# A change to a kernel

A Trainium2 kernel in raw Bass. Each change is traced through the code before it is run; then its result is given, and at the end why.

## The inputs

From the reference program:

~~~python
D_MODEL = 1024
BATCH = 1
SEQ = 512
DEPTH = 2
N_META = 16
BLOCK = 128
A_HEADS = 8
A_HEAD_DIM = 64
IDX_HEADS = 8
IDX_DIM = 64
TOPK_MAX = 256
N_BUCKETS = 32
MAX_DISTANCE = 128
B_HEADS = 4
B_QK_DIM = 128
B_V_DIM = 256
ROPE_BASE = 10000.0
C_HEADS = 16
C_HEAD_DIM = 64
D_FF = 2816
CONV_WIDTH = 3
EPS = 1e-6
A_Q = A_HEADS * A_HEAD_DIM
A_IQ = IDX_HEADS * IDX_DIM
B_QK = B_HEADS * B_QK_DIM
B_V = B_HEADS * B_V_DIM
EVEN_SPLITS = [A_Q, A_Q, A_Q, A_IQ, IDX_DIM, IDX_HEADS, B_QK, B_QK, B_V, B_V]
EVEN_IN = sum(EVEN_SPLITS)
EVEN_OUT = A_Q + B_V
C_W = C_HEADS * C_HEAD_DIM
ODD_IN = 3 * C_W
DEPTH_2 = 1
HEAD_DIM = 64
FOX_HEADS = 4
FOX_W = FOX_HEADS * HEAD_DIM
CONV_W = 256
CONV_K = 3
MLSTM_HEADS = 4
MLSTM_W = MLSTM_HEADS * HEAD_DIM
MLSTM_CHUNK = 64
SWA_Q_HEADS = 8
SWA_KV_HEADS = 2
SWA_W = SWA_Q_HEADS * HEAD_DIM
SWA_KV_W = SWA_KV_HEADS * HEAD_DIM
WINDOW = 128
Q_BLOCK = 128
REL_BUCKETS = 32
REL_MAX_DIST = 128
N_BRANCH = 4
IN_COLS = sum(SPLIT_SIZES)
def setup_inputs(seed=0):
    out = dict(first_inputs(seed))
    for name, value in second_inputs(seed + 1).items():
        if name != "x":
            out[name + "_2"] = value
    return out
def setup_inputs(seed=0):
    import zlib
    import numpy as np
    out = dict(_drawn_inputs(seed))
    spreads = {}
    factors = {'ffn_conv_b': 5.952,
     'fox_q_gain_2': 6.751,
     'fox_k_gain_2': 8.0,
     'mlstm_i_bias_2': 200.0,
     'mlstm_h_gain_2': 3.963,
     'swa_q_gain_2': 8.0,
     'swa_k_gain_2': 8.0,
     'swa_sinks_2': 171.665,
     'rel_bias_2': 2.968}
    for name, (base, spread) in spreads.items():
        noise = np.random.default_rng([zlib.crc32(name.encode()), seed]).standard_normal(out[name].shape)
        drawn = base * np.exp(spread * noise) if base else spread * noise
        out[name] = __import__('jax').numpy.asarray(drawn.astype(out[name].dtype))
    for name, factor in factors.items():
        out[name] = (out[name] * factor).astype(out[name].dtype)
    return out
~~~

## The kernel

This version passes the check below. Parts that the changes do not touch are left out, as marked.

~~~python
from contextlib import ExitStack, contextmanager
import numpy as np
import concourse.bass as bass
from concourse import mybir
F32 = mybir.dt.float32
F32R = mybir.dt.float32r
ALU = mybir.AluOpType
ACT = mybir.ActivationFunctionType
AX_X = mybir.AxisListType.X
P = 128
D = 1024
KB = D // P
META = 16
SEQ = 512
T1 = META + SEQ
# ... lines 16 to 18 left out
T2 = SEQ
DFF = 2816
FB = DFF // P
CHUNKS = [(0, 8), (8, 8), (16, 6)]
EPS = 1e-6
KEEP = 128
NEG = -1e30
CAP = 3.0e38
# ... lines 27 to 33 stand in the diff
    def enter(self, i, per):
        self.i, self.per, self.start = i, per, self.n
    def leave(self, trips):
        assert self.n - self.start == self.per, (self.n, self.start, self.per)
        self.n, self.i = self.start + self.per * trips, None
    def value(self):
        return self.n if self.i is None else self.i * self.per + self.n
# ... lines 41 to 45 left out
        self.sem, self.made, self.read = sem, Count(), {}
    def by(self, ins, k=1):
        ins.then_inc(self.sem, k)
        self.made.step(k)
    def reader(self, who):
        return self.read.setdefault(who, Count())
    def take(self, eng, who, k=1):
        eng.wait_ge(self.sem, self.reader(who).step(k))
    def last(self, eng):
        eng.wait_ge(self.sem, self.made.value())
class Stage:
    def __init__(self, name, first, units, trips=1):
        self.name, self.first, self.units, self.trips = name, first, units, trips
        self.advance = units // 4 if trips > 1 else 0
        assert trips == 1 or units % 4 == 0
        self.end = first + units * trips
def make_plan():
    plan, at = {}, 0
    def add(name, units, trips=1):
        nonlocal at
        plan[name] = Stage(name, at, units, trips)
        at += units * trips
    add("a_iq", 4), add("a_small", 1)
    add("a_v", 4), add("a_q", 4), add("a_k", 4)
    add("b_v0", 4), add("b_q0", 2), add("b_k0", 2), add("b_g0", 4)
    add("b_q1", 2), add("b_k1", 2), add("b_v1", 4)
    add("a_out", 8), add("b_g1", 4)
    add("b_out", 4, 2)
    for l in range(3):
        if l == 1:
            add("c_v", 8), add("c_qk", 16), add("c_out", 4, 2)
        if l == 2:
            add("f_v", 2), add("f_q", 2), add("f_k", 2), add("f_small", 1)
            add("woven", 28)
            for i in range(4):
                if i:
                    add(f"gates{i}", 8)
                add(f"outs{i}", 4)
            add("merge_out", 4, 2)
        for c, (_, n) in enumerate(CHUNKS):
            add(f"ffn{l}_up{c}", 4, n // 2)
            add(f"ffn{l}_down{c}", 4, 2)
    plan["total"] = at
# ... lines 89 to 95 stand in the diff
    for name, cols in (("g_mix0", 8), ("g_ffn0", 8), ("g_mix1", 8), ("g_ffn1", 8), ("g_final", 8), ("g_attn", 8),
                       ("g_ffn2", 8), ("gn", 8), ("conv0", 4 * FB), ("conv1", 4 * FB), ("conv2", 6), ("fq", 1),
                       ("fk", 1), ("sq", 1), ("sk", 1), ("mh", 2), ("rowbias", 1),
                       ("g_both", 8)):
        PARAMS[name] = (at, cols)
        at += cols
# ... lines 102 to 106 left out
def lay_extra():
    at = 0
    for name, cols in (("cap", 128), ("blockones", 128), ("stickstart", 544), ("rot", 128),
                       ("cos", 528), ("sin", 528), ("decay", 4 * 528), ("selneg", 512), ("onehot1", 384),
                       ("onehot2", 384), ("sele1", 256), ("sele2", 256), ("selu", 4)):
        EXTRA[name] = (at, cols)
        at += cols
# ... lines 114 to 119 left out
def program(nc, xT, w_all, params, consts, extra, sinks, relb1, relb2, scratch, out):
    ctx = ExitStack()
    with ctx:
        def sb(name, shape, dt=F32):
            return ctx.enter_context(nc.sbuf_tensor(name, shape, dt))
        def sem(name):
            return ctx.enter_context(nc.semaphore(name))
        def signal(name):
            return Signal(sem(name))
        ps = ctx.enter_context(nc.psum_tensor("ps", [P, 8, 512], F32))
        X = sb("X", [P, KB, T1])
        Hh, Hl = sb("Hh", [P, KB, 2 * HALF], F32R), sb("Hl", [P, KB, 2 * HALF], F32R)
        def normed(T):
            if T == T1:
                return [h.rearrange("p b (h n) -> p b h n", h=2)[:, :, :, 0:T1 // 2] for h in (Hh, Hl)]
            if T == T3:
                return [h[:, :, 0:T3] for h in (Hh, Hl)]
            return [h.rearrange("p b t -> p (b t)")[:, 0:KB * T2].rearrange("p (b t) -> p b t", t=T2) for h in (Hh, Hl)]
# ... lines 138 to 141 left out
            return x[:, b, h, c0 - h * (T1 // 2):c1 - h * (T1 // 2)]
        def norm_cols(ap, T):
            return ap.rearrange("p (h n) -> p h n", h=2) if T == T1 else ap
        YW = 10 * 512
# ... lines 146 to 152 stand in the diff
        eps = sb("eps", [P, 2])
        ARENA = 17040
        with nc.sbuf_tensor("arena_r", [P, ARENA], F32R) as arena_r:
            pass
        arena = sb("arena", [P, ARENA])
        def param(name, c=0, rows=P):
            a = PARAMS[name][0] + c
            return par[0:rows, a:a + 1]
# ... lines 161 to 164 left out
        class Cut:
            def __init__(self, at=0, arena=arena):
                self.at, self.arena = at, arena
                self.end = 2 * YW if arena is Yf else ARENA
            def __call__(self, words, rows=P, **dims):
                v = self.arena[0:rows, self.at:self.at + words]
                self.at += words
                assert self.at <= self.end, self.at
                if dims:
# ... lines 174 to 180 stand in the diff
        acc_free = [sem(f"acc_free{j}") for j in range(4)]
        x_landed = [sem(f"x_landed{q}") for q in range(4)]
        par_landed, cst_landed = sem("par_landed"), sem("cst_landed")
        dve = signal("dve_chain")
        acts = signal("act_chain")
        pool_zero = sem("pool_zero")
        h_ready = signal("h_ready")
        y_ready = signal("y_ready")
        sq_made, sq_used, rms_sum, rms_std = (signal(n) for n in ("sq_made", "sq_used", "rms_sum", "rms_std"))
        n_hi = signal("n_hi")
# ... lines 191 to 207 left out
        block = ctx.enter_context(nc.Block())
        @contextmanager
        def loop(eng, trips, counts):
            with eng.Fori(0, trips) as i:
# ... lines 212 to 214 left out
            for c, _ in counts:
# ... lines 216 to 220 left out
        def unit(stage, b, i=0):
            u = stage.first + b
            return u % 4, i * stage.advance + (u // 4 + 1)
        def acc(j, T):
            return ps[:, 2 * j:2 * j + 2, 0:T // 2] if T != T2 else ps[:, 2 * j, :]
        def cols(ap, T):
            return ap.rearrange("p (h n) -> p h n", h=2) if T != T2 else ap
# ... lines 228 to 246 stand in the diff
                    for part, (w, x) in enumerate(((wh, xh), (wh, xl), (wl, xh))):
                        for h, (c0, c1) in enumerate(spans(T, b)):
                            mm = pe.matmul(ps[:, 2 * j + h, 0:c1 - c0], w[:, j, k, :], moving(x, k, c0, c1),
                                           start=(k == 0 and part == 0), stop=(k == KB - 1 and part == 2))
                    if k == KB - 1:
# ... lines 252 to 264 stand in the diff
                    mm = pe.matmul(ps[:, bank + h, 0:c1 - c0], w[:, j, k, :], moving(x_, blk, c0, c1),
                                   start=(first and part == 0), stop=(last and part == 2))
            return mm
        def woven_group(pe, u, k, bank, before, x=None, last=KB - 1, T=T1):
            j, n = u % 4, u // 4 + 1
            if k == 0:
                pe.wait_ge(split_ready[j], n)
                pe.wait_ge(acc_free[before % 4], before // 4 + 1)
            mm = three_products(pe, bank, j, k, x if x else normed(T), k, k == 0, k == last, T)
            if k == last:
                mm.then_inc(unit_done[j], 1)
        def woven_evac(v, u, bank, dst, scale=1.0):
            v.wait_ge(unit_done[u % 4], u // 4 + 1)
            o, src, r = cols(dst, T1), ps[:, bank:bank + 2, 0:264], cols(rs_view(T1), T1)
            if scale == 1.0:
                ins = v.tensor_tensor(o, src, r, ALU.mult)
            else:
                ins = v.scalar_tensor_tensor(out=o, in0=src, scalar=scale, in1=r, op0=ALU.mult, op1=ALU.mult)
            ins.then_inc(acc_free[u % 4], 1)
        def woven_split(act, u):
            n = u // 4 + 1
            act.wait_ge(unit_done[u % 4], n)
            split_hi(act, u % 4, (n + 1) * 16)
        def pe_units(pe, stage, T, src=None, blocks=tuple(range(KB)), groups=None, only=None, start=0, ready=None):
            sh, sl = src if src else normed(T)
            def body(i):
                for b in (range(stage.units) if only is None else only):
                    j, n = unit(stage, b, i)
                    pe.wait_ge(split_ready[j], n)
                    if stage.first + b >= 4:
                        pe.wait_ge(acc_free[j], n - 1)
                    gs = groups(b) if groups else [(0, (sh, sl), list(enumerate(blocks)))]
                    for bank, (sh_, sl_), ks in gs:
                        for at, (k, blk) in enumerate(ks):
                            if ready is not None and b == 0:
                                pe.wait_ge(y_ready.sem, ready + k + 1)
                            for part, (w, x) in enumerate(((wh, sh_), (wh, sl_), (wl, sh_))):
# ... lines 302 to 305 left out
                    mm.then_inc(unit_done[j], 1)
            if stage.trips == 1:
                body(0)
            else:
                with pe.Fori(start, stage.trips) as i:
                    body(i)
        def rs_view(T):
            return Yf[:, KB * T1:KB * T1 + T] if T != T2 else arena[:, ARENA - T2:ARENA]
        def evac_units(v, stage, T, dst, scale=1.0, only=None):
            r = cols(rs_view(T), T)
            for b in (range(stage.units) if only is None else only):
                j, n = unit(stage, b)
                v.wait_ge(unit_done[j], n)
                o = cols(dst[:, b, :], T)
                if scale == 1.0:
                    ins = v.tensor_tensor(o, acc(j, T), r, ALU.mult)
                else:
                    ins = v.scalar_tensor_tensor(out=o, in0=acc(j, T), scalar=scale, in1=r, op0=ALU.mult,
                                                 op1=ALU.mult)
                ins.then_inc(acc_free[j], 1)
        def evac_trip(v, stage, i, dst, n):
            for b in range(n):
                j, k = unit(stage, b, i)
# ... lines 329 to 336 stand in the diff
                act.wait_ge(unit_done[j], n)
                split_hi(act, j, (n + 1) * 16)
        def split_trips(act, stage):
            with act.Fori(0, stage.trips) as i:
                split_after(act, stage, range(stage.units), i)
        def evac_act(act, stage, T, dst, func, only=None):
            for b in (range(stage.units) if only is None else only):
                j, n = unit(stage, b)
                act.wait_ge(acc_free[j], n)
                split_hi(act, j, (n + 1) * 16)
                sig["gate_act"].by(act.activation(dst[:, b, :], dst[:, b, :], func))
        def residual_units(v, stage, T, off):
            with v.Fori(0, stage.trips) as i:
                for b in range(stage.units):
                    residual_unit(v, stage, T, off, i, b)
        def residual_unit(v, stage, T, off, i, b):
            j, n = unit(stage, b, i)
            v.wait_ge(unit_done[j], n)
            x = X[:, bass.ds(i * 4 + b, 1), off:off + T]
            x = x.rearrange("p a (h n) -> p (a h) n", h=2) if T != T2 else x.rearrange("p a n -> p (a n)")
            v.tensor_tensor(x, acc(j, T), x, ALU.add).then_inc(acc_free[j], 1)
        YBLK = {T: (lambda part, T=T: part[:, 0:(KB if T == T1 else 10) * T].rearrange("p (b t) -> p b t", t=T))
                for T in (T1, T2)}
        def norm_views(T, both=False):
            cut = Cut()
            sq, total = cut(4 * T, a=4), cut(T)
            return (sq, total) + ((cut(4 * T, a=4), cut(T)) if both else ())
        def first_rs():
            return Yf[:, KB * T1:KB * T1 + T2]
        def rsqrt(act, done, dst, src, bias, scale):
# ... lines 367 to 374 stand in the diff
            if both:
                mm = pe.matmul(ps[:, 2 * j + 1, :], ones, views[3], start=True, stop=True)
# ... lines 377 to 399 stand in the diff
                ins = act.activation(views[0][:, b % 4], x, ACT.Square)
# ... lines 401 to 415 stand in the diff
            else:
                rsqrt(act, rms_std, cols(rs, T), acc(j, T), eps[:, 0:1], 1.0 / D)
            if then is not None:
                act.preload_act_table(then)
        def norm_dve(v, stage, T, off, gain, first, both=False):
# ... lines 421 to 427 stand in the diff
                    n_hi.take(v, "dve")
                    h_ready.by(v.scalar_tensor_tensor(out=xl[:, c], in0=norm_cols(X[:, c, off:off + T], T),
                                                      scalar=param(gain, c), in1=xh[:, c].bitcast(F32),
                                                      op0=ALU.mult, op1=ALU.subtract))
                    sq_made.take(v, "dve")
                    for sq, total in ((views[0], views[1]), (views[2], views[3]))[:1 + both] if both else (views,):
                        if c:
                            ins = v.tensor_tensor(total, total, sq[:, c % 4], ALU.add)
                        else:
                            ins = v.tensor_copy(total, sq[:, 0])
                        if both and total is views[1]:
                            dve.by(ins)
                    sq_used.by(ins)
                    sq_used.last(v)
            j, _ = unit(*first)
            rs = rs_view(T)
            if both:
                sig["rs_first"].take(v, "dve")
                dve.by(v.tensor_tensor(rs, ps[:, 2 * j + 1, :], first_rs(), ALU.mult))
                dve.last(v)
                sig["rs_mean"].by(v.tensor_tensor(rs, rs, first_rs(), ALU.mult))
# ... lines 449 to 457 stand in the diff
            return cut(2 * (T + 2), a=2), cut(2 * TU, a=2), cut(2 * TU, a=2), cut(2 * TU, a=2)
        def ffn_act(act, l):
            T, TU = FFN_T[l]
            gs, c1, sg, t = ffn_views(T, TU)
            conv = l < 2
            for c, (m0, n) in enumerate(CHUNKS):
# ... lines 464 to 467 left out
                with loop(act, n // 2, counts) as i:
                    split_after(act, st, range(2), i)
                    for mm in range(2):
                        if conv:
                            sig["g_conv"].take(act, "act")
                        else:
                            j, k = unit(st, mm, i)
                            act.wait_ge(acc_free[j], k)
                        sig["g_silu"].by(act.activation(sg[:, mm], c1[:, mm], ACT.Silu))
                    for mm in range(2):
                        j, k = unit(st, 2 + mm, i)
                        act.wait_ge(acc_free[j], k)
                        sig["prod_hi"].by(act.activation(
                            YBLK[TU](Yh)[:, bass.ds(i * 2 + mm, 1), :].rearrange("p a n -> p (a n)"), t[:, mm],
                            ACT.Copy))
                        split_hi(act, j, (k + 1) * 16)
                if c < 2:
                    split_trips(act, PLAN[f"ffn{l}_down{c}"])
                elif l == 2:
                    split_after(act, PLAN["ffn2_down2"], range(4))
        def ffn_dve(v, l, off):
# ... lines 489 to 492 left out
            rs = rs_view(T)
            for c, (m0, n) in enumerate(CHUNKS):
# ... lines 495 to 502 left out
                with loop(v, n // 2, counts) as i:
# ... lines 504 to 507 left out
                    for mm in range(2):
                        j, k = unit(st, mm, i)
                        v.wait_ge(unit_done[j], k)
# ... lines 511 to 523 left out
                    for mm in range(2):
# ... lines 525 to 528 left out
                        v.wait_ge(unit_done[j], k)
# ... lines 530 to 542 left out
        def ffn_pe(pe, l):
            T, TU = FFN_T[l]
            pe_first(pe, [(PLAN[f"ffn{l}_up0"], b) for b in range(4)], T)
            for c, (m0, n) in enumerate(CHUNKS):
                pe_units(pe, PLAN[f"ffn{l}_up{c}"], T, start=(c == 0))
                before = y_ready.reader("pe").value()
# ... lines 549 to 581 left out
        def turn_copy(eng, who, jobs, scale=1.0, between=None, base=6, first=0, centred=None):
# ... lines 583 to 604 left out
        def v_jobs(vT, V, T, nb):
            jobs = []
            for s in range(-(-T // P)):
                R = min(P, T - P * s)
# ... lines 609 to 618 left out
        def tables_store(act, tb):
            sig["v_made"].take(act, "act")
            act.activation(tb["vec"][0], ps[0:8, 6, 0:384], ACT.Copy)
            sig["v_copied"].by(act.activation(tb["vec"][1], ps[0:8, 7, 0:384], ACT.Copy))
            sig["v_copied"].last(act)
            for which in range(2):
                act.dma_start(scratch[which], tb["vec"][which]).then_inc(v_written, 16)
# ... lines 626 to 648 left out
        S_BANK, F_BANK, T_BANK, O_AT, M_AT_BANK = 0, 4, 2, 6, 7
        def both(bank):
            return ps[:, bank:bank + 2, :].rearrange("p a b -> p (a b)")
        def pairs_views(cut, tail, width=T1):
            L, PT = cut(4 * width, a=2, h=2), cut(2 * 640, h=2)
            D, small = tail(4 * P, a=2, h=2), tail(20)
            return dict(L=L, PT=PT, D=D, **pairs_small(small))
        def pairs_small(small):
            views = (small[:, 4 * a:4 * a + 4].rearrange("p (a h) -> p a h", a=2) for a in range(4))
# ... lines 658 to 660 left out
        def pairs_pe(pe, cases, p, done=0, fill=None):
            N = len(cases)
            for n in range(N + 3):
                if fill:
                    fill(n, 0)
                if 0 <= n - 3 < N:
                    m, c = n - 3, cases[n - 3]
                    R = c["R"]
# ... lines 669 to 677 left out
                if 0 <= n - 2 < N:
                    m, c = n - 2, cases[n - 2]
                    R = c["R"]
# ... lines 681 to 694 left out
        def pairs_act(act, cases, p, done=0, fill=None):
            N = len(cases)
            for n in range(N + 3):
# ... lines 698 to 709 left out
                if n < N:
                    c, a = cases[n], n % 2
                    R, K = c["R"], c["K"]
                    act.wait_ge(sig["p_logits"].sem, done + n + 1)
                    for hh in range(2):
# ... lines 715 to 717 left out
                        if c["sink"] is not None:
                            ins = act.activation(p["es"][:, a, hh:hh + 1], c["sink"][hh], ACT.Exp, scale=-1.0,
                                                 bias=p["nm"][0:R, a, hh:hh + 1])
# ... lines 721 to 723 left out
        def pairs_dve(v, cases, p, done=0, fill=None, between=None):
            N = len(cases)
            for n in range(N + 3):
# ... lines 727 to 733 left out
                if n < N:
                    c, a = cases[n], n % 2
                    R, K = c["R"], c["K"]
# ... lines 737 to 760 left out
        def dsa_views():
            cut = Cut()
            iq, ikk = cut(4 * T1, b=4), cut(T1)
            w = Cut()
            rq, rk = w(2 * T1, b=2), w(2 * T1, b=2)
            at = cut.at
            rvT = cut(4 * T1, b=4)
            hank = Cut(at)(2048)
            at = cut.at
            V = cut(5 * 512, t=5)
            w = Cut(at)
            onehot, vec = [w(384, rows=33) for _ in range(2)], [w(384, rows=8) for _ in range(2)]
            relu = Cut(at)(4 * 512, a=2, h=2)
            A = cut(1344)
            at = cut.at
            tail = Cut(YW + KB * T1, Yf)
            p = pairs_views(cut, tail, 640)
            w = Cut(at)
            vT, iwT = w(4 * T1, b=4), w(T1)[64:72]
            cap = tail(P)
            split = Cut(cut.at, arena_r)
            TBh, TBl, ident_r = split(2048), split(2048), split(P)
            cut = Cut(split.at)
            iwt, m8, rel = cut(32, t=4), cut(8), [cut(8, rows=33) for _ in range(2)]
            PTm = cut(2 * P, h=2)
            masks = [None]
            for i in range(1, 5):
                a = sum(P * x + META for x in range(1, i))
                masks.append(A[:, a:a + P * i + META])
            heads = lambda t: t.rearrange("p (h c) -> p h c", h=8)
            return dict(q=YBLK[T1](Yf[:, 0:YW])[:, 4:8], k=YBLK[T1](Yf[:, YW:2 * YW])[:, 4:8], iq=iq, ikk=ikk, rq=rq,
                        rk=rk, rvT=rvT, V=V, relu=relu, masks=masks, p=p, vT=vT, iwT=iwT, cap=cap, TBh=heads(TBh),
                        TBl=heads(TBl), TBhl=(TBh, TBl), ident_r=ident_r, iwt=iwt, m8=m8, PTm=PTm,
                        tables=dict(rel=rel, onehot=onehot, vec=vec, hank=hank))
# ... lines 795 to 797 left out
        def dsa_cases(d):
            cases = []
            for i, (q0, q1) in enumerate(QTILE):
                R, K = q1 - q0, P * i + META
                for b in range(4):
# ... lines 803 to 835 left out
                    add = causal[0:META, 384:384 + META] if i == 0 else d["masks"][i]
# ... lines 837 to 931 left out
        def dsa_dve(v):
# ... lines 933 to 935 left out
            v.wait_ge(unit_done[j], n)
            r, w = cols(rs_view(T1), T1), ps[:, 2 * j:2 * j + 2, 0:264]
            v.tensor_tensor(cols(d["ikk"][0:64], T1), w[0:64], r[0:64], ALU.mult)
            v.tensor_tensor(cols(d["iwT"], T1), w[64:72], r[64:72], ALU.mult).then_inc(acc_free[j], 1)
# ... lines 940 to 1014 left out
        def ret_views():
            cut = Cut()
# ... lines 1017 to 1046 left out
        def ret_fill_pe(pe, u, k, ks):
            if ks == KB:
                a = u - PLAN["b_q1"].first
                before = PLAN["b_g0"].first + 2 + a if a < 2 else u - 2 if a < 4 else u - 1
                if u == RET_LAST:
                    if k == 0:
                        pe.wait_ge(sig["ret_std"].sem, 4)
                    before = u - 4
                woven_group(pe, u, k, ret_bank(u), before)
            else:
                before = u - 2 if u > PLAN["a_out"].first else PLAN["b_v1"].end - 4
# ... lines 1058 to 1061 left out
        def ret_fill_dve(v, u, k, ks):
# ... lines 1063 to 1071 left out
            if 0 <= b < PLAN["a_out"].units:
                v.wait_ge(unit_done[u % 4], u // 4 + 1)
                x = cols(X[:, b, :], T1)
                bank = ret_bank(u)
                v.tensor_tensor(x, ps[:, bank:bank + 2, 0:264], x, ALU.add).then_inc(acc_free[u % 4], 1)
# ... lines 1077 to 1090 left out
        def ret_score(pe, d, g, n):
            hh, s, c0, c1 = RET_PIECES[n]
            q, k = d["qk"][g]
            R = KEYTILE[s][1]
# ... lines 1095 to 1313 left out
        def b_out_pe(pe):
# ... lines 1315 to 1319 left out
            for ks in (range(4), range(4, 6), range(6, 8)):
                pe.wait_ge(sig["ret_lo"].sem, ks[-1] + 1)
                for b in range(4):
                    u = st.first + b
                    for k in ks:
                        j = u % 4
                        if k == 0:
                            pe.wait_ge(split_ready[j], u // 4 + 1)
                            pe.wait_ge(acc_free[j], u // 4)
                        mm = three_products(pe, 2 * j, j, k, y, (k + 4) % 8, k == 0, k == KB - 1)
                    if ks[-1] == KB - 1:
                        mm.then_inc(unit_done[j], 1)
            pe_units(pe, st, T1, y, blocks=(4, 5, 6, 7, 0, 1, 2, 3), start=1)
        PAIRS = 8
# ... lines 1334 to 1345 left out
        CQK = PLAN["c_qk"]
# ... lines 1347 to 1350 left out
        def stick_views():
            cut = Cut()
# ... lines 1353 to 1375 left out
        def out_group(pe, b, k, i=0):
            st = PLAN["c_out"]
            j, n = unit(st, b, i)
            if k == 0:
                pe.wait_ge(split_ready[j], n)
# ... lines 1381 to 1388 left out
            if k == KB - 1:
                mm.then_inc(unit_done[j], 1)
        def stick_z(pe, n):
# ... lines 1392 to 1394 left out
            if x == 0:
                before, filled = unit(CQK, 2 * b + 1)
                pe.wait_ge(acc_free[before], filled)
# ... lines 1398 to 1436 left out
        def stick_pe(pe):
# ... lines 1438 to 1448 left out
            groups = iter([(stick_group, u, k) for u in range(2, 2 * PAIRS) for k in range(KB)] +
# ... lines 1450 to 1477 left out
        def stick_act(act):
# ... lines 1479 to 1486 left out
            for n in range(STEPS + 2):
                b, x = n // 3, n % 3
                if n < STEPS:
# ... lines 1490 to 1493 left out
                    for out, sign, at in ((d["keep"], 1.0, 0), (d["rest"], -1.0, 1)):
                        ins = act.activation(by_head(out[x], x, at)[:, :, 0:w], ps[:, bank:bank + 2, 0:w], ACT.Sigmoid,
                                             scale=sign)
# ... lines 1497 to 1557 left out
        WOVEN = PLAN["woven"].first
# ... lines 1559 to 1561 left out
        def fill_pe(pe, u, k):
            before = u - 2 if u >= WOVEN + 2 else max(x for x in range(WOVEN) if x % 4 == F_BANK // 2)
# ... lines 1564 to 1567 left out
        def fill_dve(v, u, k):
            if k == KB - 1:
                dst, scale = fill_outs()[u - WOVEN]
                v.wait_ge(unit_done[u % 4], u // 4 + 1)
# ... lines 1572 to 1585 left out
        def b2_views():
# ... lines 1587 to 1596 left out
            wide = lambda word0, n: at(word0, n * T2, a=n)
# ... lines 1598 to 1641 left out
        def fox_cases(d):
            cases = []
            for t in range(4):
                for b in range(2):
# ... lines 1646 to 1656 left out
                    cases.append(dict(
                        R=P, K=K, scores=scores, src=[ps[:, hh, 0:K] for hh in range(2)],
                        add=[d["NC"][:, 2 * b + hh, 0:K] for hh in range(2)], tiles=tiles,
# ... lines 1660 to 1693 left out
        def fox_act(act, fill):
# ... lines 1695 to 1709 left out
            bias = par[64:68, PARAMS["rowbias"][0]:PARAMS["rowbias"][0] + 1]
# ... lines 1711 to 1745 left out
        def fox_dve(v, fill):
# ... lines 1747 to 1751 left out
            v.wait_ge(unit_done[j], n)
            v.tensor_tensor(d["z"], ps[0:68, 2 * j, :], rs_view(T2)[0:68], ALU.mult).then_inc(acc_free[j], 1)
# ... lines 1754 to 1834 left out
        def mlstm_w(act, d, n):
# ... lines 1836 to 1839 left out
            for hh in range(2):
                h = 2 * b + hh
                ins = act.activation(d["W"][:, n % 2, hh, 0:T2 - P * s], d["NC"][:, h, P * s:T2], ACT.Exp,
                                     bias=d["ue"][:, 4 * s + h:4 * s + h + 1])
# ... lines 1844 to 1949 left out
        def swa_cases(d):
            cases = []
            for b in range(4):
                for t in range(4):
# ... lines 1954 to 1963 left out
                    cases.append(dict(
                        R=P, K=K, scores=scores, src=[ps[:, hh, 0:K] for hh in range(2)],
                        add=[d["TB"][:, b + 4 * hh, 0:K][:, ::-1] for hh in range(2)], tiles=tiles,
# ... lines 1967 to 1974 left out
        def swa_fill(fill, last=None):
# ... lines 1976 to 2051 left out
        def merge_first(pe, i):
            j, n = unit(PLAN["outs0"], 0)
            if i == 0:
                pe.wait_ge(sig["p_logits"].sem, DSA_STEPS + FOX_STEPS + SWA_STEPS)
                pe.wait_ge(split_ready[j], n)
# ... lines 2057 to 2062 left out
            if i == 1:
                mm.then_inc(unit_done[j], 1)
        def merge_pe(pe):
# ... lines 2066 to 2070 left out
            before = y_ready.reader("pe").value()
# ... lines 2072 to 2077 left out
            for b, ks in ready + [(b, range(8)) for b in range(4, 8)]:
                for k in ks:
                    if b == 0:
                        pe.wait_ge(y_ready.sem, before + k + 1)
# ... lines 2082 to 2086 left out
        def merge_act(act):
            d = b2_views()
            for i in range(4):
# ... lines 2090 to 2098 left out
                for mm in range(2):
                    sig["mg_sum"].take(act, "act")
                    sig["mg_hi"].by(act.activation(d["hi"][:, 2 * i + mm], d["MG"][:, mm], ACT.Copy))
        def merge_dve(v):
            d = b2_views()
            t, MG = d["t"], d["MG"]
            for i in range(4):
                if i:
                    st = PLAN[f"gates{i}"]
                    for b in range(8):
                        j, n = unit(st, b)
                        v.wait_ge(unit_done[j], n)
                        v.tensor_tensor(d["G"][b], acc(j, T2), rs_view(T2), ALU.mult).then_inc(acc_free[j], 1)
                sig["out_gate"].take(v, "dve", 8)
                st = PLAN[f"outs{i}"]
                for mm in range(2):
                    for a, (b, bank) in enumerate(((mm, 0), (mm, 1), (2 + mm, 0), (2 + mm, 1))):
                        j, n = unit(st, b)
                        v.wait_ge(unit_done[j], n)
# ... lines 2118 to 2124 left out
                        if a:
                            ins = v.tensor_tensor(t[:, 0] if a < 3 else MG[:, mm], t[:, 0], t[:, 1], ALU.add)
# ... lines 2127 to 2132 left out
                for mm in range(2):
                    sig["mg_hi"].take(v, "dve")
                    y_ready.by(v.tensor_tensor(d["lo"][:, 2 * i + mm], MG[:, mm], d["hi"][:, 2 * i + mm].bitcast(F32),
                                               ALU.subtract))
# ... lines 2137 to 2157 stand in the diff
                j, n = unit(last, b)
                sp.wait_ge(acc_free[j], n)
            sp.dma_start(blocks[:, 0:4], X[:, 0:4, META:META + T2]).then_inc(out_stored, 16)
            for b in range(4):
                j, n = unit(last, b, 1)
                sp.wait_ge(acc_free[j], n)
                sp.dma_start(blocks[:, 4 + b], X[:, 4 + b, META:META + T2]).then_inc(out_stored, 16)
            sp.wait_ge(out_stored, 5 * 16)
        @block.gpsimd
        def _(pool):
            pool.memset(eps[:, 0:1], EPS).then_inc(pool_zero, 1)
            pool.memset(eps[:, 1:2], 64 * EPS).then_inc(pool_zero, 1)
# ... lines 2170 to 2182 stand in the diff
                ret_pe(pe, g, Fill(lambda u, k, ks: ret_fill_pe(pe, u, k, ks), ret_groups(g)))
            b_out_pe(pe)
            ffn_pe(pe, 0)
            stick_pe(pe)
            ffn_pe(pe, 1)
            fill = Fill(lambda u, k: fill_pe(pe, u, k), WOVEN_GROUPS)
            fox_pe(pe, fill)
            mlstm_pe(pe, fill)
            swa_pe(pe, fill)
            merge_pe(pe)
# ... lines 2193 to 2204 stand in the diff
            for g in range(2):
                ret_act(act, g, Fill(lambda u, k, ks: ret_fill_act(act, u, k, ks), ret_groups(g)))
            norm_act(act, PLAN["b_out"], T1, 0, "g_ffn0", (PLAN["ffn0_up0"], 3), ACT.Silu)
            ffn_act(act, 0)
            norm_act(act, PLAN["ffn0_down2"], T1, 0, "g_mix1", (PLAN["c_v"], 3))
            stick_act(act)
            norm_act(act, PLAN["c_out"], T3, META - LEAD, "g_ffn1", (PLAN["ffn1_up0"], 3), ACT.Silu)
            ffn_act(act, 1)
            sig["gain_both"].take(act, "act")
            norm_act(act, PLAN["ffn1_down2"], T2, META, "g_both", (PLAN["f_q"], 1), both=True)
# ... lines 2215 to 2220 left out
            norm_act(act, PLAN["merge_out"], T2, META, "g_ffn2", (PLAN["ffn2_up0"], 3), ACT.Silu)
            ffn_act(act, 2)
        @block.vector
        def _(v):
            tables_dve(v, dsa_views()["tables"])
# ... lines 2226 to 2232 stand in the diff
                ret_dve(v, g, Fill(lambda u, k, ks: ret_fill_dve(v, u, k, ks), ret_groups(g)))
            norm_dve(v, PLAN["b_out"], T1, 0, "g_ffn0", (PLAN["ffn0_up0"], 3))
            ffn_dve(v, 0, 0)
            norm_dve(v, PLAN["ffn0_down2"], T1, 0, "g_mix1", (PLAN["c_v"], 3))
            stick_dve(v)
            norm_dve(v, PLAN["c_out"], T3, META - LEAD, "g_ffn1", (PLAN["ffn1_up0"], 3))
            ffn_dve(v, 1, META)
            norm_dve(v, PLAN["ffn1_down2"], T2, META, "g_both", (PLAN["f_q"], 1), both=True)
# ... lines 2241 to 2245 left out
            norm_dve(v, PLAN["merge_out"], T2, META, "g_ffn2", (PLAN["ffn2_up0"], 3))
# ... lines 2247 to 2293 left out
def lay_weights(a):
    wide = np.zeros((UNITS, P, KB, P), np.float32)
# ... lines 2296 to 2327 left out
    small = np.zeros((D, 68), np.float32)
# ... lines 2329 to 2334 left out
    first = np.concatenate([a["w_fox_out_2"][0], a["w_conv_out_2"][0]], 0)
    second = np.concatenate([a["w_mlstm_out_2"][0], a["w_swa_out_2"][0][order]], 0)
    for i in range(4):
        for b in range(4):
            many(w, 3340 + 1024 * b + 256 * i, 2)
        many(first, 256 * i, 2), many(second, 256 * i, 2)
# ... lines 2341 to 2348 stand in the diff
        at = PARAMS[name][0]
        par[:v.shape[0], at:at + v.shape[1]] = v
    blocks = lambda v: v.reshape(-1, P).T
    put("g_mix0", blocks(a["norm_mix"][0])), put("g_mix1", blocks(a["norm_mix"][1]))
# ... lines 2353 to 2355 left out
    for l in range(2):
        w = np.concatenate([a["ffn_conv_w"][l], a["ffn_conv_b"][l][None]], 0)
        put(f"conv{l}", w.reshape(4, FB, P).transpose(2, 1, 0).reshape(P, 4 * FB))
    put("conv2", a["conv_w_2"][0].reshape(3, 2, P).transpose(2, 1, 0).reshape(P, 6))
# ... lines 2360 to 2366 left out
def kernel(**inputs):
# ... lines 2368 to 2371 left out
    arrays = {
        "xT": np.ascontiguousarray(np.concatenate([a["meta_tokens"], a["x"][0]], 0).T),
        "w_all": lay_weights(a), "params": lay_small(a), "consts": consts, "extra": extra,
        "sinks": np.ascontiguousarray(a["swa_sinks_2"]), "relb1": np.ascontiguousarray(a["rel_bias"]),
        "relb2": np.ascontiguousarray(a["rel_bias_2"]),
# ... lines 2377 to 2381 left out
    out = nc.dram_tensor("out", [D, T2], F32, kind="ExternalOutput").ap()
    program(nc, h["xT"], h["w_all"], h["params"], h["consts"], h["extra"], h["sinks"], h["relb1"], h["relb2"], scratch,
# ... lines 2384 to 2386 left out
~~~

## The check

Each version is built for the chip and then run in the instruction-level simulator with its race detector on. The run must end, and the outputs must be finite and agree with the reference within bounds. A version can fail by a data race, a semaphore race, a deadlock, NaN or inf, wrong values, a read of memory that it has not written, or a refusal by the build. The simulator fills memory that was never written with NaN and refuses most reads of bytes that still belong to an earlier tile. The race detector takes semaphore waits and drains, with what follows from them, as order. Queue order serves between TensorE's matmuls and transposes, except in the row-tile case below; on another engine it does not order a compute instruction's write after an earlier compute instruction's read, whatever the distance. It also counts as data races, when nothing orders them, two engines on one PSUM bank and 32-partition quadrant, reads included; two matmuls from different row tiles of one tiling mode into one bank and quadrant; and two Pool instructions in which different Q7 cores both read or both write the same 16 partitions, the cores being counted from each operand's start partition. A wait on an engine's compute instruction covers its earlier compute instructions. Most reads of SBUF or PSUM bytes last written under another tensor's name are refused, padding included.

## Change 1, to the kernel above

~~~diff
--- before.py
+++ after.py
@@ -27,7 +27,6 @@
 TAKEN = -3.4e38
 TAKEN_LIMIT = -3.2e38
 START = 3 * 16
-LOADS_UNITS = 2
 class Count:
     def __init__(self):
         self.n, self.i, self.per, self.start = 0, None, 0, 0
@@ -89,7 +88,6 @@
     return plan
 PLAN = make_plan()
 UNITS = PLAN["total"]
-LOADS = UNITS // LOADS_UNITS
 PARAMS = {}
 def lay_params():
     at = 0
@@ -146,7 +144,7 @@
         with nc.sbuf_tensor("Yf", [P, 2 * YW], F32) as Yf:
             pass
         Yh, Yl = sb("Yh", [P, YW], F32R), sb("Yl", [P, YW], F32R)
-        raw = sb("raw", [P, 2, KB, 256])
+        raw = sb("raw", [P, 4, KB, P])
         wh, wl = sb("wh", [P, 4, KB, P], F32R), sb("wl", [P, 4, KB, P], F32R)
         par = sb("par", [P, NPARAM])
         cst = sb("cst", [P, NCONST])
@@ -174,7 +172,7 @@
                     k = list(dims)
                     v = v.rearrange(f"p ({' '.join(k)} z) -> p {' '.join(k)} z", **dims)
                 return v
-        raw_landed = [sem(f"raw_landed{s}") for s in range(2)]
+        raw_landed = [sem(f"raw_landed{j}") for j in range(4)]
         hi_split = sem("hi_split")
         split_ready = [sem(f"split_ready{j}") for j in range(4)]
         unit_done = [sem(f"unit_done{j}") for j in range(4)]
@@ -228,19 +226,29 @@
         def wait_evacuated(eng, stage):
             for j in range(4):
                 eng.wait_ge(acc_free[j], (stage.end - j + 3) // 4)
-        NORM_AT = 5
+        NORM_AT, FIRST_NORM_AT, FIRST_SUMS = 5, 6, 7
+        def still():
+            return arena[:, ARENA - T2:ARENA]
+        def first_sums(pe):
+            pe.wait_ge(pool_zero, 3)
+            for _ in range(FIRST_SUMS):
+                pe.matmul(ps[:, 7, :], still()[:, 0:P], still(), start=True, stop=True)
         def pe_first(pe, units, T, before=None, both=False):
             js, ns = unit(*units[3])
             xh, xl = normed(T)
-            for group in [(k, units[:3]) for k in range(KB)] + [(k, units[3:]) for k in range(KB)]:
+            early = 3 if before is not None else 0
+            groups = [(0, units[:1]), (1, units[:1]), (0, units[1:2]), (1, units[1:2]), (2, units[:2]), (0, units[2:3]),
+                      (1, units[2:3]), (2, units[2:3])] if early else []
+            groups += [(k, units[:3]) for k in range(early, KB)] + [(k, units[3:]) for k in range(KB)]
+            for group in groups:
                 k = group[0]
-                if len(group[1]) == 3:
+                if group[1][0] == units[0]:
                     h_ready.take(pe, "pe")
                 for stage, b in group[1]:
                     j, n = unit(stage, b)
                     if k == 0:
                         pe.wait_ge(split_ready[j], n)
-                        if len(group[1]) == 1:
+                        if group[1] == units[3:]:
                             rms_std.take(pe, "pe")
                         elif stage.first + b >= 4:
                             pe.wait_ge(acc_free[j], n - 1)
@@ -252,13 +260,13 @@
                         mm.then_inc(unit_done[j], 1)
                 if k == 3 and len(group[1]) == 3 and before is not None:
                     tables_product(pe, dsa_views()["tables"])
-                if k == NORM_AT and len(group[1]) == 3:
+                if k == (FIRST_NORM_AT if early else NORM_AT) and len(group[1]) == 3:
                     if before is not None:
                         before.take(pe, "pe")
                         pe.wait_ge(cst_landed, 16)
                     else:
                         pe.wait_ge(acc_free[js], ns - 1)
-                    norm_pe(pe, T, js, both)
+                    norm_pe(pe, T, js, both, first_views() if early else None)
         def three_products(pe, bank, j, k, x, blk, first, last, T=T1):
             for part, (w, x_) in enumerate(((wh, x[0]), (wh, x[1]), (wl, x[0]))):
                 for h, (c0, c1) in enumerate(halves(T)):
@@ -329,8 +337,8 @@
                 v.wait_ge(unit_done[j], k)
                 v.tensor_tensor(dst[:, b], acc(j, T2), rs_view(T2), ALU.mult).then_inc(acc_free[j], 1)
         def split_hi(act, j, landed):
-            act.wait_ge(raw_landed[j // 2], landed)
-            act.activation(wh[:, j], raw[:, j // 2, :, P * (j % 2):P * (j % 2) + P], ACT.Copy).then_inc(hi_split, 1)
+            act.wait_ge(raw_landed[j], landed)
+            act.activation(wh[:, j], raw[:, j], ACT.Copy).then_inc(hi_split, 1)
         def split_after(act, stage, units, i=0):
             for b in units:
                 j, n = unit(stage, b, i)
@@ -367,8 +375,8 @@
             acts.by(act.activation(dst, src, ACT.Ln, bias=bias, scale=scale))
             acts.last(act)
             done.by(act.activation(dst, dst, ACT.Exp, scale=-0.5))
-        def norm_pe(pe, T, j, both):
-            views = norm_views(T, both)
+        def norm_pe(pe, T, j, both, views=None):
+            views = views or norm_views(T, both)
             sq_used.take(pe, "pe", KB)
             for h, (c0, c1) in enumerate(halves(T)):
                 mm = pe.matmul(ps[:, 2 * j + h, 0:c1 - c0], ones, views[1][:, c0:c1], start=True, stop=True)
@@ -377,23 +385,16 @@
             rms_sum.by(mm)
         def norm_act(act, stage, T, off, gain, first, then=None, both=False):
             views = norm_views(T, both)
-            if stage is not None:
-                act.preload_act_table_set("natural_log_exp_and_others")
+            act.preload_act_table_set("natural_log_exp_and_others")
             for b in range(KB):
-                if stage is None and b == 2:
-                    for j in (2, 3):
-                        split_hi(act, j, 16)
-                if stage is None:
-                    act.wait_ge(x_landed[b // 2], 16)
-                else:
-                    j, n = unit(stage, b % 4, b // 4)
-                    if stage is PLAN["b_out"] and b < 4:
-                        act.wait_ge(unit_done[j], n)
-                        split_hi(act, j, (n + 1) * 16)
-                    act.wait_ge(acc_free[j], n)
+                j, n = unit(stage, b % 4, b // 4)
+                if stage is PLAN["b_out"] and b < 4:
+                    act.wait_ge(unit_done[j], n)
+                    split_hi(act, j, (n + 1) * 16)
+                act.wait_ge(acc_free[j], n)
                 x = X[:, b, off:off + T]
                 n_hi.by(act.activation(normed(T)[0][:, b], norm_cols(x, T), ACT.Copy, scale=param(gain, b)))
-                if stage is not None and not (stage is PLAN["b_out"] and b < 4):
+                if not (stage is PLAN["b_out"] and b < 4):
                     split_hi(act, j, (n + 1) * 16)
                 if b >= 4:
                     sq_used.take(act, "act")
@@ -401,15 +402,11 @@
                 if both:
                     ins = act.activation(views[2][:, b % 4], x, ACT.Square, scale=param("g_final", b))
                 sq_made.by(ins)
-            if stage is None:
-                tables_store(act, dsa_views()["tables"])
             sq_used.take(act, "act", 4)
             j, _ = unit(*first)
             rms_sum.take(act, "act")
             rs = rs_view(T)
-            if stage is None:
-                rms_std.by(act.activation(cols(rs, T), acc(j, T), ACT.Sqrt, bias=eps[:, 0:1], scale=1.0 / D))
-            elif both:
+            if both:
                 rsqrt(act, sig["rs_first"], first_rs(), acc(j, T), eps[:, 0:1], 1.0 / D)
                 sig["rs_mean"].take(act, "act")
                 rsqrt(act, sig["rs_second"], rs, rs, eps[:, 0:1], 1.0 / D)
@@ -421,7 +418,7 @@
             views = norm_views(T, both)
             xh, xl = normed(T)
             for b in range(KB + 1):
-                if b < KB and stage is not None:
+                if b < KB:
                     residual_unit(v, stage, T, off, b // 4, b % 4)
                 if b:
                     c = b - 1
@@ -449,9 +446,58 @@
                 sig["rs_second"].take(v, "dve")
                 rms_std.by(v.tensor_tensor(rs, rs, first_rs(), ALU.mult))
             rms_std.take(v, "dve")
-            if stage is None:
-                dve.by(v.reciprocal(rs, rs))
-                dve.last(v)
+        def first_views():
+            cut = Cut()
+            return cut(KB * T1, a=KB), cut(T1)
+        def first_act(act, gain, first):
+            squares, _ = first_views()
+            def block(b):
+                act.wait_ge(x_landed[b // 2], 16)
+                n_hi.by(act.activation(normed(T1)[0][:, b], norm_cols(X[:, b, :], T1), ACT.Copy, scale=param(gain, b)))
+            def square(b):
+                sq_made.by(act.activation(squares[:, b], X[:, b, :], ACT.Square))
+            split_hi(act, 0, 16)
+            act.wait_ge(par_landed, 16)
+            block(0), block(1)
+            split_hi(act, 1, 16)
+            square(0), square(1)
+            block(2)
+            split_hi(act, 2, 16)
+            block(3)
+            square(2)
+            block(4)
+            split_hi(act, 3, 16)
+            block(5), square(3), block(6), square(4), block(7)
+            square(5), square(6), square(7)
+            tables_store(act, dsa_views()["tables"])
+            sq_used.take(act, "act", KB)
+            j, _ = unit(*first)
+            rms_sum.take(act, "act")
+            rms_std.by(act.activation(cols(rs_view(T1), T1), acc(j, T1), ACT.Sqrt, bias=eps[:, 0:1], scale=1.0 / D))
+        def first_dve(v, gain):
+            squares, total = first_views()
+            xh, xl = normed(T1)
+            def low(j):
+                v.wait_ge(hi_split, j + 1)
+                v.tensor_tensor(wl[:, j], raw[:, j], wh[:, j].bitcast(F32), ALU.subtract).then_inc(split_ready[j], 1)
+            def block(b):
+                n_hi.take(v, "dve")
+                h_ready.by(v.scalar_tensor_tensor(out=xl[:, b], in0=norm_cols(X[:, b, :], T1), scalar=param(gain, b),
+                                                  in1=xh[:, b].bitcast(F32), op0=ALU.mult, op1=ALU.subtract))
+            def add(b):
+                sq_made.take(v, "dve")
+                if b:
+                    sq_used.last(v)
+                    sq_used.by(v.tensor_tensor(total, total, squares[:, b], ALU.add))
+                else:
+                    sq_used.by(v.tensor_copy(total, squares[:, 0]))
+            low(0), block(0), block(1)
+            low(1), block(2), add(0)
+            low(2), block(3), add(1), block(4), add(2), block(5), add(3), block(6), block(7)
+            low(3), add(4), add(5), add(6), add(7)
+            rms_std.take(v, "dve")
+            dve.by(v.reciprocal(rs_view(T1), rs_view(T1)))
+            dve.last(v)
         FFN_T = [(T1, T1), (T3, T2), (T2, T2)]
         def ffn_views(T, TU):
             cut = Cut()
@@ -2137,21 +2183,19 @@
                 y_ready.last(v)
         @block.sync
         def _(sp):
-            def load(n, s):
-                sp.dma_start(raw[:, s].rearrange("p k c -> p (k c)"),
-                             w_all[bass.ds(n, 1)].rearrange("a p c -> (a p) c")).then_inc(raw_landed[s], 16)
+            def load(u, j):
+                sp.dma_start(raw[:, j].rearrange("p k c -> p (k c)"),
+                             w_all[bass.ds(u, 1)].rearrange("a p c -> (a p) c")).then_inc(raw_landed[j], 16)
             sp.dma_start(par[:, :], params).then_inc(par_landed, 16)
-            load(0, 0)
             xs = xT.rearrange("(b p) t -> p b t", p=P)
             for q in range(4):
+                load(q, q)
                 sp.dma_start(X[:, 2 * q:2 * q + 2, :], xs[:, 2 * q:2 * q + 2, :]).then_inc(x_landed[q], 16)
-                if q == 0:
-                    load(1, 1)
             sp.dma_start(cst[:, :], consts).then_inc(cst_landed, 16)
-            with sp.Fori(1, LOADS // 2) as i:
-                for s in range(2):
-                    sp.wait_ge(split_ready[2 * s + 1], i * 1)
-                    load(i * 2 + s, s)
+            with sp.Fori(1, UNITS // 4) as i:
+                for j in range(4):
+                    sp.wait_ge(split_ready[j], i * 1)
+                    load(i * 4 + j, j)
             last = PLAN["ffn2_down2"]
             blocks = out.rearrange("(b p) t -> p b t", p=P)
             for b in range(4):
@@ -2170,13 +2214,14 @@
             def split_lo(i):
                 for j in range(4):
                     pool.wait_ge(hi_split, i * 4 + (j + 1))
-                    pool.tensor_tensor(wl[:, j], raw[:, j // 2, :, P * (j % 2):P * (j % 2) + P],
+                    pool.tensor_tensor(wl[:, j], raw[:, j],
                                        wh[:, j].bitcast(F32), ALU.subtract).then_inc(split_ready[j], 1)
-            split_lo(0)
+            pool.memset(still(), 0.0).then_inc(pool_zero, 1)
             with pool.Fori(1, UNITS // 4) as i:
                 split_lo(i)
         @block.tensor
         def _(pe):
+            first_sums(pe)
             dsa_pe(pe)
             ret_first_pe(pe)
             for g in range(2):
@@ -2193,12 +2238,10 @@
             ffn_pe(pe, 2)
         @block.scalar
         def _(act):
+            act.preload_act_table(ACT.Sqrt)
             tables_load(act, dsa_views()["tables"])
             act.wait_ge(pool_zero, 2)
-            for j in range(2):
-                split_hi(act, j, 16)
-            act.wait_ge(par_landed, 16)
-            norm_act(act, None, T1, 0, "g_mix0", (PLAN["a_iq"], 3))
+            first_act(act, "g_mix0", (PLAN["a_iq"], 3))
             tables_reload(act, 0, dsa_views()["tables"]["hank"])
             dsa_act(act)
             ret_first_act(act)
@@ -2226,7 +2269,7 @@
             v.wait_ge(par_landed, 16)
             a, b, c = (PARAMS[n][0] for n in ("g_both", "g_final", "g_attn"))
             sig["gain_both"].by(v.tensor_tensor(par[:, a:a + KB], par[:, b:b + KB], par[:, c:c + KB], ALU.mult))
-            norm_dve(v, None, T1, 0, "g_mix0", (PLAN["a_iq"], 3))
+            first_dve(v, "g_mix0")
             dsa_dve(v)
             ret_first_dve(v)
             for g in range(2):
@@ -2341,8 +2384,7 @@
     many(a["w_merge_out_2"][0], 0, 8)
     ffn(a["w_up_2"][0], a["w_gate_2"][0], a["w_down_2"][0])
     assert at[0] == UNITS
-    wide = wide.reshape(LOADS, 2, P, KB, P).transpose(0, 2, 3, 1, 4)
-    return np.ascontiguousarray(wide).reshape(LOADS, P, KB * 2 * P)
+    return wide.reshape(UNITS, P, KB * P)
 def lay_small(a):
     par = np.zeros((P, NPARAM), np.float32)
     def put(name, v):
~~~

### Trace

1. Hunks in order.
- `LOADS_UNITS` and `LOADS` go; `raw` becomes `[P, 4, KB, P]`, and `raw_landed` has four semaphores.
- `still()`, `first_sums` and `FIRST_NORM_AT` arrive; they touch `arena[:, ARENA - T2:ARENA]`, PSUM bank 7 and `pool_zero`.
- `pe_first` gets staggered first groups; `norm_pe` takes a `views` argument.
- `split_hi` and `split_lo` index `raw[:, j]`.
- `norm_act` and `norm_dve` lose their `stage is None` branches; `first_views`, `first_act` and `first_dve` replace them.
- SP loads one unit per DMA. Pool swaps `split_lo(0)` for `pool.memset(still(), 0.0)`, raising `pool_zero` to 3.
- PE calls `first_sums`; ScalarE preloads Sqrt and calls `first_act`; `lay_weights` keeps the unit layout.

2. Raw ring. `raw` had 2*8*256 = 4096 words and now has 4*8*128 = 4096, so space is equal. `load(q, q)` fills units 0..3. In the loop at i=1, slot 0 waits `split_ready[0] >= 1` and loads unit 4. Its landing makes `raw_landed[0]` 32, which `split_hi(act, j, (n + 1) * 16)` with n=1 awaits. At i=2 the wait is 2 and the landed value becomes 48. At the last trip i = UNITS//4 - 1 the same form holds. `wide.reshape(UNITS, P, KB * P)` matches `"p k c -> p (k c)"`. Each semaphore has one load in flight, since the next load follows the splits of the previous one. This agrees.

3. Does `split_ready` change engine safely? DVE's `low(j)` makes the first increment on each j, after `hi_split >= j + 1`. ScalarE issues its first four splits in order 0,1,2,3. Pool's second increment needs `hi_split >= 5`; the fifth split waits for unit 4's raw data, which waits for DVE's `split_ready[0]`, and for `unit_done[0]`. For j=3, the split of unit 7 needs `raw_landed[3]` of 32, behind `split_ready[3] >= 1`. The two writers of `wl[:, j]` are ordered by that chain.

4. Do the `pe_first` counts hold? The groups are (0,u0), (1,u0), (0,u1), (1,u1), (2,u0u1), (0,u2), (1,u2), (2,u2), then k=3..7 on three units, then u3. `h_ready.take` fires when the first unit is `units[0]`: k=0, 1, 2, then 3..7, eight takes for eight `h_ready.by`. Each k of u1 and u2 comes after the corresponding take. The u3 groups take `rms_std` at k=0, since `group[1] == units[3:]`. No group is left short.

5. Could the staggering deadlock? PE at k=3 needs h_ready 4, which DVE gives at `block(3)` after `low(2)`. `low(2)` needs the third split, and ScalarE issues it after `block(2)`. PE needs `split_ready[2]` before group (0,u2), and DVE has no wait on PE there. At k=6 PE awaits `before`, which `tables_store` gives once `v_made` has come at k=3. `norm_pe` then awaits `sq_used` 8, which DVE reaches after `low(3)`. ScalarE passes its own `sq_used` and `rms_sum` takes after that. No cycle appears among the printed waits.

6. Square buffers. `first_views` gives squares at words 0..4224 and total at 4224..4752. ScalarE writes eight distinct blocks, so there is no reuse. `add(b)` waits `sq_used.last` before rewriting total. What in `dsa_views` sits there early? `iq` takes 0..2112, `ikk` 2112..2640, `rvT` 2640..4752; `hank` starts at 2640 and ends at 4688. `tables_reload` fills `hank` only after `first_act` has taken all eight `sq_used` and `rms_sum`, so the reads of squares and total are behind it. `onehot` and `vec` start at 4752, exactly where total ends. Clear by zero words, but clear.

7. Now the other new arena region: `still()` is 17040 - 512 = 16528 up to 17040. What table data lies in it? Continue the layout: `V` 4752..7312; `A` 7312..8656; `pairs_views(cut, tail, 640)` takes L of 2560 to 11216 and PT of 1280 to 12496. `split = Cut(cut.at, arena_r)` places TBh to 14544, TBl to 16592, `ident_r` to 16720. `cut = Cut(split.at)` then gives `iwt` 16720..16752, `m8` to 16760, and `rel` as two 8-word views on 33 rows at 16760..16776. PTm ends at 17032, within the assertion. So both `rel` tables lie wholly inside `still()`.

8. When is `rel` written? It is in `tables=dict(rel=rel, onehot=onehot, vec=vec, hank=hank)`, handed to `tables_load(act, ...)` and `tables_dve(v, ...)`, the opening work on ScalarE and near the top on VectorE. The bodies are left out. `tables_product(pe, ...)` runs after k=3 and yields the `ps[0:8, 6, 0:384]` rows that `tables_store` copies; eight rows from a 33-row contraction means `rel` and `onehot` are its operands. The bias tables must therefore be in `rel` before that point, brought in by the opening load.

9. Is that load ordered with `pool.memset(still(), 0.0)`? The third `pool_zero` increment is awaited only by `pe.wait_ge(pool_zero, 3)`. ScalarE calls `tables_load` before `act.wait_ge(pool_zero, 2)`, and 2 is met by the two `eps` memsets ahead of the new one. The untouched helper bodies cannot wait for 3, since `pool_zero` reached only 2 in the earlier code. Pool waits for nothing before its memset. So the zero fill and the writes of `rel` touch the same words with no order either way. If the zeroes come last, the bias tables are lost as well.

10. The seven matmuls of `first_sums` read all 512 columns of `still()` too. They follow the memset, but have no wait on the `rel` load, so a second unordered pair exists: a PE read against the table write at 16760..16776.

11. Remaining places. `first_sums` writes bank 7; `tables_product` and `norm_pe` also use it on PE, and queue order serves between TensorE instructions with no row tiling. Operands are F32 SBUF in and F32 PSUM out, [128 x 512], one bank, as the Trainium skill's PSUM page requires. `rs_view(T1)` lies in Yf, away from `still()`.

12. Weighing: ring, counts and the square buffers hold. The warm-up region overlaps `rel`, and the memset lacks any order with the early table writes on every schedule. The detector should meet this pair near the very start, ahead of any value comparison. The one reservation is that the body of `tables_load` is not printed. The forecast is a data race in SBUF on the `rel` words.

Verdict before the run: it fails with a data race (chance of passing: 8 in 100).

### Result

The version failed with a data race.

~~~text
RaceCondition: Single-core race (core 0)
WRITE(arena) without proper synchronization with prior op WRITE(arena) which is DVE instruction #1, but this WRITE is only synchronized with DVE instructions through #0.
Prior Instruction I-14279 : DVE Memset out=[dt.float32@arena_set+562040:[[17040, 1], [1, 8]]] mode=Const constant=4048155338 
Current Instruction I-119 :  PL Memset out=[dt.float32@arena_set+16528:[[17040, 128], [1, 512]]] mode=Const constant=0  update:S[pool_zero]++1
~~~

## Trying a fix

Step 9 found it. The prior line's 562040 is 32 * 17040 + 16760: `rel`'s row 32, eight words, written by VectorE. The current line's Pool memset covers 16528 to 17040. `still()` needs 512 words outside the early tables; `V[:, 4]`, 6800 to 7312, also clears step 10's pair.

~~~diff
--- before.py
+++ after.py
@@ -229,5 +229,5 @@
         NORM_AT, FIRST_NORM_AT, FIRST_SUMS = 5, 6, 7
         def still():
-            return arena[:, ARENA - T2:ARENA]
+            return dsa_views()["V"][:, 4]
         def first_sums(pe):
             pe.wait_ge(pool_zero, 3)
~~~

`V[:, 4]` lies beyond `first_views` (to 4752) and `onehot` and `vec` (to 6288), so no early table shares it. Later VectorE and ScalarE writers stand behind `rms_std` or `rms_sum`, hence behind PE's warm-up reads and the memset. The space total is unchanged and no count moves. The risks are a left-out helper reaching past its tables and a second fault hidden behind this early race, perhaps around PSUM bank 7; both look small. Chance of passing: 87 in 100.

The patched version passed the check.

The pass confirms that a fill on `V[:, 4]` meets no unordered access in the simulator; the patched version was not run on a chip. It cures the fault: fill and warm-up reads leave the words of `rel`, no wait is added, and no part of the change is given up. That no early helper reaches these words rested on left-out bodies. The words from 8656, where `L` and `vT` start, would likely serve too, but that was not run.

## Why change 1 failed

The check decides it: two engines' writes to the same bytes need a wait or a drain, or what follows from them, as order. Before the change Pool wrote nothing in `arena` at start-up, so the early table writes there had no Pool write to meet.

A chip would be exposed too. The Trainium skill's overview page says that engines run in parallel and synchronize only through semaphores. Zeros landing last would erase the table words. That outcome was not run.

The trace in hindsight. Steps 7 and 9 decided it, and they hold: the layout sum puts `rel` inside `still()`, and Pool waits for nothing before its memset.

Step 8 partly, and the reservation in step 12 wholly, rested on left-out helper bodies. Both leaned towards `tables_load`, while the reported partner is a VectorE memset; step 8 had also named `tables_dve`. The overlap with the VectorE write is settled. The message names neither a pair with the opening load nor step 10's PE read against the writes of `rel`. The patched version has neither, since `still()` no longer touches those words.

To carry over. When a change adds a scratch fill in a shared arena, add up every view laid over its words, small ones included, and look for order, by a wait, a drain or what follows from them, between the fill and every read or write of those words.
